# A change to a kernel

A Trainium2 kernel in Tile. Each change is traced through the code before it is run; then its result is given, and at the end why.

## The inputs

From the reference program:

~~~python
D_MODEL = 2048
BATCH = 1
SEQ = 1024
DEPTH = 1
DEC_BATCH = 1
DEC_SEQ = 512
PAST_LEN = 128
N_MEM = 256
DIL_PAIRS = ((128, 1), (512, 4), (2048, 16))
N_DIL = 3
A_HEADS = 4
A_HD = 128
A_WIDTH = A_HEADS * A_HD
B_HEADS = 8
Q_LORA = 512
KV_LORA = 512
D_NOPE = 128
D_ROPE = 64
D_V = 128
B_WIDTH = B_HEADS * D_V
ROPE_BASE = 10000.0
Q_BLOCK = 128
C_HEADS = 4
C_HD = 128
C_WIDTH = C_HEADS * C_HD
D_MIX = A_WIDTH + B_WIDTH + C_WIDTH
N_BUCKETS = 32
MAX_DISTANCE = 1024
EPS = 1e-6
NEG = -1e30
IN_SIZES = (N_DIL * A_WIDTH, A_WIDTH, A_WIDTH, A_WIDTH,
            Q_LORA, KV_LORA, D_ROPE, B_WIDTH,
            C_WIDTH, C_WIDTH)
D_IN = sum(IN_SIZES)
kernel_name = 'hybrid_dilated_mla_memory_encoder'
_drawn_inputs = setup_inputs
def setup_inputs(seed: int = 0) -> dict:
    key = jax.random.key(seed)
    ks = jax.random.split(key, 16)
    def w(k, shape, fan_in):
        return jax.random.normal(k, shape, jnp.float32) * (fan_in ** -0.5)
    def gain(k, dim):
        return 1.0 + 0.01 * jax.random.normal(k, (DEPTH, dim), jnp.float32)
    return {
        'x_prompt': jax.random.normal(ks[0], (BATCH, SEQ, D_MODEL), jnp.float32),
        'x_sample': jax.random.normal(ks[1], (DEC_BATCH, DEC_SEQ, D_MODEL), jnp.float32),
        'mem_prompt': jax.random.normal(ks[2], (BATCH, N_MEM, D_MODEL), jnp.float32),
        'mem_sample': jax.random.normal(ks[3], (DEC_BATCH, N_MEM, D_MODEL), jnp.float32),
        'pre_gain': gain(ks[4], D_MODEL),
        'w_in': w(ks[5], (DEPTH, D_MODEL, D_IN), D_MODEL),
        'q_gain': gain(ks[6], Q_LORA),
        'w_uq': w(ks[7], (DEPTH, Q_LORA, B_HEADS * (D_NOPE + D_ROPE)), Q_LORA),
        'kv_gain': gain(ks[8], KV_LORA),
        'w_ukv': w(ks[9], (DEPTH, KV_LORA, B_HEADS * (D_NOPE + D_V)), KV_LORA),
        'mem_gain': gain(ks[10], D_MODEL),
        'w_mem_kv': w(ks[11], (DEPTH, D_MODEL, 2 * C_WIDTH), D_MODEL),
        'w_out': w(ks[12], (DEPTH, D_MIX, D_MODEL), D_MIX),
        'post_gain': gain(ks[13], D_MODEL),
        'rel_bias': 0.5 * jax.random.normal(ks[14], (N_BUCKETS, N_DIL * A_HEADS), jnp.float32),
    }
def setup_inputs(seed=0):
    import zlib
    import numpy as np
    out = dict(_drawn_inputs(seed))
    spreads = {}
    factors = {'pre_gain': 4.446, 'q_gain': 8.0, 'kv_gain': 8.0, 'mem_gain': 8.0, 'post_gain': 7.833}
    for name, (base, spread) in spreads.items():
        noise = np.random.default_rng([zlib.crc32(name.encode()), seed]).standard_normal(out[name].shape)
        drawn = base * np.exp(spread * noise) if base else spread * noise
        out[name] = __import__('jax').numpy.asarray(drawn.astype(out[name].dtype))
    for name, factor in factors.items():
        out[name] = (out[name] * factor).astype(out[name].dtype)
    return out
~~~

## The kernel

This version passes the check below. Parts that the changes do not touch are left out, as marked.

~~~python
from contextlib import ExitStack
import numpy as np
import concourse.bass as bass
import concourse.tile as tile
from concourse import mybir
from concourse.masks import make_identity
from concourse._compat import with_exitstack
F32 = mybir.dt.float32
F32R = mybir.dt.float32r
AF = mybir.ActivationFunctionType
ALU = mybir.AluOpType
AX = mybir.AxisListType
# ... lines 13 to 16 left out
P = 128
D = 2048
NC_D = D // P
T_P, T_S = 1024, 512
NT = T_P + T_S
# ... lines 22 to 50 left out
class Timeline:
    def __init__(self):
        self.at = {}
    def put(self, step, fn, *args):
        self.at.setdefault(step, []).append((fn, args))
    def run(self, step):
        for fn, args in self.at.pop(step, []):
            fn(*args)
@with_exitstack
def hybrid_layer(ctx: ExitStack, tc: tile.TileContext, x_prompt, x_sample, mem_prompt, mem_sample,
# ... lines 61 to 63 left out
    w_in, w_uq, w_ukv, w_mem_kv, w_out = (w[0] for w in (w_in, w_uq, w_ukv, w_mem_kv, w_out))
    x_rows = lambda t: (x_prompt[0, t:t + P, :] if t < T_P else x_sample[0, t - T_P:t - T_P + P, :])
    y_rows = lambda t: (y_prompt[0, t:t + P, :] if t < T_P else y_sample[0, t - T_P:t - T_P + P, :])
    consts = ctx.enter_context(tc.tile_pool(name="consts", bufs=1))
    dram = ctx.enter_context(tc.tile_pool(name="scratch", bufs=1, space=DRAM))
    def pool(**kw):
        return tc.tile_pool(reuse_waits="tile", **kw)
    def scratch(name, shape):
        return dram.tile(list(shape), F32, name=name)
    qaT = [scratch(f"qaT{i}", (P, NT)) for i in range(12)]
    kaT = [scratch(f"kaT{i}", (P, NT)) for i in range(4)]
    agT = [scratch(f"agT{i}", (P, NT)) for i in range(4)]
    cT = {k: scratch(f"c{k}T", (512, NT)) for k in ("q", "kv")}
    krT = scratch("krT", (64, NT))
    ksT = scratch("ksT", (P, NT))
    bgT = [scratch(f"bgT{i}", (P, NT)) for i in range(8)]
    xqT = [scratch(f"xqT{i}", (2 * P, NT)) for i in range(4)]
    xgT = [scratch(f"xgT{i}", (P, NT)) for i in range(4)]
    va = scratch("va", (NT, 512))
    mkT = [scratch(f"mkT{i}", (2 * P, 2 * N_MEM)) for i in range(4)]
    mv = scratch("mv", (2, 2 * N_MEM, 512))
    qnT = [scratch(f"qnT{i}", (P, NT)) for i in range(8)]
    qrT = [scratch(f"qrT{i}", (P, NT)) for i in range(4)]
    knT = [scratch(f"knT{i}", (P, NT)) for i in range(8)]
    vb = [scratch(f"vb{i}", (NT, 256)) for i in range(4)]
# ... lines 89 to 94 stand in the diff
    make_identity(nc, ident)
    eps = consts.tile([P, 1], F32, name="eps")
    nc.vector.memset(eps, EPS)
    warm = consts.tile([P, 1], F32, name="warm")
    nc.scalar.activation(warm, eps, AF.Copy, scale=2.0)
    def gain_columns(name, g, n):
        t = consts.tile([P, n], F32, name=name)
        nc.sync.dma_start(t, g[0].rearrange("(c p) -> p c", p=P))
        return t
    def f(ap):
        return ap.bitcast(F32)
# ... lines 106 to 108 left out
    ps_m = low.enter_context(pool(name="ps_m", bufs=6, space=PSUM))
    ps_t = low.enter_context(pool(name="ps_t", bufs=2, space=PSUM))
    tail = ExitStack()
    sp = tail.enter_context(pool(name="sp", bufs=4, side="right"))
    with ExitStack() as ph:
        ap = {}
        for names in (("A11", "A12"), ("S3", "S2")):
            ap.update(dict.fromkeys(names, ph.enter_context(pool(name="operands" + names[0], bufs=1))))
        rp = ph.enter_context(pool(name="ring", bufs=7))
# ... lines 118 to 120 left out
        LEAD = 4
        steps, before, after = [], Timeline(), Timeline()
        def ring(name, *shape):
            return rp.tile([P] + list(shape), F32, tag="ring", name=name)
# ... lines 125 to 129 left out
            return sp.tile([P, 512], F32, tag="st", name="st")
        def store_parts(out, st, i):
            H = ep.tile([P, 512], F32R, tag="junk" + "vs"[i % 2], name="H")
# ... lines 133 to 136 left out
        def split_weights(shape, src, scale=1.0, engine=nc.vector):
            H = op.tile([P] + shape, F32R, tag="H", name="wH")
            L = op.tile([P] + shape, F32R, tag="L", name="wL")
# ... lines 140 to 146 left out
        def row_squares(x, parts, ss):
            for i, k, engine in parts:
                junk = ep.tile([P, 512], F32, tag="junk" + engine, name="junk")
# ... lines 150 to 164 left out
        OPS = ("A11", "A12", "S3", "S2", "A22", "S1", "S4")
        MI = 13
        MP = (4,30)
# ... lines 168 to 176 left out
        def mem_weights(col, k, c0=0, c1=4):
# ... lines 178 to 205 left out
            def prep():
                engine = nc.gpsimd if MP[0] <= c + col // 32 < MP[1] else nc.vector
                mem["op"].append(split_weights([512], mem["w", col, c // 4][:, c % 4, :], engine=engine))
            def run():
                if c == 0:
                    mem["acc"] = [product_bank() for _ in range(4)]
                wH, wL = mem["op"].pop(0)
                hH, hL = (t[:, c % 4, :] for t in mem["h", c // 4])
                for j, a in enumerate(mem["acc"]):
                    s = slice(P * j, P * j + P)
                    for i, (w, h) in enumerate(((wH, hH), (wH, hL), (wL, hH))):
                        lhsT, rhs = (w[:, s], h) if col == 0 else (h[:, s], w)
                        nc.tensor.matmul(a, lhsT=lhsT, rhs=rhs, start=(c == 0 and i == 0),
                                         stop=(c == NC_D - 1 and i == 2))
# ... lines 220 to 251 left out
        for col in (0, 512):
            for c in range(NC_D):
                steps.append(mem_step(col, c))
        X, R, A, ss, rc, rows = {}, {}, {}, {}, {}, {}
# ... lines 256 to 270 left out
            rows[b, t] = as_rows(rc[b, t], 2, stage() if b else ep.tile([P, 512], F32, tag="T3", name="rr", bufs=2))
# ... lines 272 to 291 left out
            return ap["A22"].tile([P, 8, 256], F32, tag=tag, name="h") if tag else place_ring(n)
        def place_ring(n):
            return ring("h", 8, 256)
        SUMS = {"S3": ("A11", "A21", -1), "S1": ("A21", "A22", 1), "S2": ("A22", "S3", -1), "S4": ("A12", "S2", -1)}
# ... lines 296 to 313 left out
        def pair(b, col, dest, finish, scale=1.0):
# ... lines 315 to 318 left out
            def load(k):
                B[k] = ring("w", 8, 256)
                nc.sync.dma_start(B[k], w_in[1024 * k:1024 * k + 1024, col:col + 256].rearrange("(c p) n -> p c n", p=P))
# ... lines 322 to 336 left out
                        T3[i] = ep.tile([P, 4, P], F32, tag="T3", name="T3", bufs=2)
# ... lines 338 to 340 left out
            def t3(i):
                T3[i] = ep.tile([P, 4, P], F32, tag="T3", name="T3", bufs=2)
                nc.gpsimd.tensor_sub(T3[i], block(1, 1, i), block(0, 1, i))
            def t1(i):
                nc.gpsimd.tensor_sub(block(0, 0, i), block(0, 1, i), block(0, 0, i))
            def t2(i):
                nc.gpsimd.tensor_sub(block(0, 1, i), block(1, 1, i), block(0, 0, i))
            def t4(i):
                nc.gpsimd.tensor_sub(block(1, 0, i), block(0, 1, i), block(1, 0, i))
            def prep(j, i):
                if b and j < 2:
                    src = B["first"][:, 8 * j + 4 * i:8 * j + 4 * i + 4, :]
                elif j == 2:
                    src = T3[i]
                else:
                    src = block(*((0, 0), (1, 0), None, (0, 1), (1, 0), (0, 0), (1, 1))[j], i)
                parts[j, i] = split_weights([4, P], src, scale)
            def run(j, i):
                if i == 0:
                    M[j] = product_bank()[:, :256]
                wH, wL = parts.pop((j, i))
                hH, hL = A[b, OPS[j]]
                for c in range(4):
                    for x, (w, h) in enumerate(((wH, hH), (wH, hL), (wL, hH))):
                        nc.tensor.matmul(M[j], lhsT=w[:, c, :], rhs=h[:, 4 * i + c, :], start=(i == c == x == 0),
                                         stop=(i == 1 and c == 3 and x == 2))
# ... lines 367 to 406 left out
            def finish(n, st):
                c = slice(512 * b, 512 * b + 512)
                if kind == "parts":
                    return store_parts((out[n][:P, c], out[n][P:, c]), st, n)
                if kind == "silu":
                    nc.scalar.activation(st, st, AF.Silu)
                nc.sync.dma_start(out[n][:, c], st)
# ... lines 414 to 425 left out
            def finish(n, st):
                got[n] = st
                if n:
                    for i in range(2):
                        before.put(now[0] + 2 + i, turn, i)
            return finish
        now = [0]
        def key_rope(b):
            t0 = len(steps)
            K, parts = {}, {}
            def load():
                K["w"] = ring("rw", NC_D, 64)
                nc.sync.dma_start(K["w"], w_in[:, C_KR:C_KR + 64].rearrange("(c p) n -> p c n", p=P))
            def change():
                nc.vector.tensor_sub(K["w"][:, 8:, :], K["w"][:, 8:, :], K["w"][:, :8, :])
            def prep(j, i):
                W = op.tile([P, 4, P], F32R, tag="H", name="rW")
                c = (0, 8, 8)[j] + 4 * i
                src = K["w"][:, c:c + 4, :]
                nc.scalar.copy(W[:, :, :64], src)
                nc.vector.tensor_sub(W[:, :, 64:], src, f(W[:, :, :64]))
                parts[j, i] = W
            def run(j, i):
# ... lines 449 to 451 left out
                for t, n in (((0, "A11"), (1, "S1")), ((0, "A12"),), ((1, "A22"),))[j]:
                    a = K["acc"][:, 256 * t:256 * t + 256]
                    hH, hL = A[b, n]
                    for c in range(4):
# ... lines 456 to 458 left out
                        nc.tensor.matmul(a[:64], lhsT=W[:, c, :64], rhs=hL[:, 4 * i + c, :], start=False, stop=last,
                                         skip_group_check=True)
            def leave():
                low, st = stage()[:64], stage()[:64]
                nc.scalar.copy(low, K["acc"][64:])
                nc.vector.tensor_add(st, K["acc"][:64], low)
                nc.sync.dma_start(krT[:, 512 * b:512 * b + 512], st)
# ... lines 466 to 471 left out
        CR, SQ = {}, {}
        def low_rank(b, kind, u):
# ... lines 474 to 477 left out
            def finish(n, st):
                low_rank_square(kind, st, u == n == 0)
                if u == n == 1:
                    before.put(now[0] + 4, low_rank_sums, kind)
                    before.put(now[0] + 8, low_rank_norm, b, kind)
            return dest, finish
        def low_rank_square(kind, s, first):
# ... lines 485 to 487 left out
            else:
                s2 = ep.tile([P, 512], F32, tag="junks", name="s2")
# ... lines 490 to 496 left out
            SQ[kind] = ep.tile([P, 4, 2], F32, tag="col", name="col", bufs=2)
            nc.scalar.activation(SQ[kind], pc[:, :8].rearrange("p (a b) -> p a b", b=2), AF.Sqrt, bias=eps, scale=1.0 / 512)
            nc.vector.reciprocal(SQ[kind], SQ[kind])
        def low_rank_norm(b, kind):
# ... lines 501 to 503 left out
            raw = CR[kind]
# ... lines 505 to 524 left out
        def hankel(g, off, parts, w):
            u = u_rows[g]
            return bass.AP(tensor=u.tensor, offset=u.offset + off, ap=[[1, parts], [U_LEN, 4], [1, w]])
        kinds = ((0, P, 256), (1, P, 256), (2, 64, P), (2, 32, P))
        def bias_load(k):
            g, blk, w = kinds[k]
            t = ring("hk", 2, 4, 256)
# ... lines 532 to 538 left out
                    q0 = P - blk - blk * i
                    nc.sync.dma_start(hk[q0:q0 + blk, :, blk * i:blk * i + blk], hankel(2, 192 - blk, blk, blk))
        def bias_turn(k, h):
            w = kinds[k][2]
            pb = turn_bank()
            nc.tensor.matmul(pb[:, :w], lhsT=BT["fl"], rhs=BT[k][:, 0, h, :w], start=True, stop=True)
# ... lines 545 to 550 stand in the diff
        def quarters(b, at, place, kept):
            for t in range(2):
                load, squares, inverse, turn, pace = at[t]
                for k in range(2):
                    before.put(load, x_load, b, t, k)
                    for i in range(2):
                        before.put(squares + pace * (2 * k + i) // 4, x_squares, b, t, k, i)
                before.put(inverse, x_inverse, b, t)
                before.put(turn - (2 if kept else 1), x_spread, b, t)
                for k in range(2):
                    for c in range(0, 8, 2):
                        before.put(turn + pace * (8 * k + c) // 8, x_turn, b, t, k, c, place)
                    if kept:
                        before.put(turn + pace * (k + 1), h_store, b, QUARTERS[t][k], QUARTERS[t][k])
        def operands(b, t0, splits):
# ... lines 566 to 568 left out
        def sums(b, t0, at, places, pace):
            for n in at:
                for i in range(2):
                    before.put(t0 + at[n] + pace * i, combine, b, n, places[n], i, nc.vector)
        quarters(0, ((8, 10, 12, 15, 2), (10, 13, 15, 18, 2)), place_first, False)
# ... lines 574 to 576 left out
        for b in range(3):
# ... lines 578 to 587 left out
            for u in range(2):
                pair(b, C_XQ + 256 * u, plain, store(xqT[2 * u:2 * u + 2], b, "parts"), A_SCALE)
# ... lines 590 to 599 left out
            end = len(steps)
            if b == 0:
                s = start + 6 + 14 * 5
                before.put(s, bias_fetch)
                for g in range(3):
                    before.put(s + 7 + 2 * g, bias_rows, g)
                for k in range(4):
# ... lines 607 to 612 stand in the diff
                HL, HC, HS, pace = ((6,7,8,20),(12,16,20,26),(16,20,24,30),2)
                for n, at in zip(("A11", "A21", "A22", "A12"), HL):
                    before.put(s + at, h_load, b + 1, n)
                places = {"S3": "A11", "S1": "A21", "S2": "A22", "S4": "A12"}
                sums(b + 1, s, dict(zip(places, HC)), places, pace)
                for n, at in zip(places, HS):
                    before.put(s + at, h_store, b + 1, n, places[n])
                for n, at in AL.items():
                    before.put(end - 14 + at, h_load, b + 1, n)
                operands(b + 1, end - 14, AT)
        n_steps, ready = len(steps), 0
        with tc.manual_schedule(engines=IN_ORDER):
            for t in range(-LEAD, n_steps):
                now[0] = t
                before.run(t)
                while ready < min(n_steps, t + (2 if t < 20 else LEAD) + 1):
                    steps[ready][0]()
                    ready += 1
                if t >= 0:
                    steps[t][1]()
                after.run(t)
        now[0] = n_steps
        last_leave = lambda rest=before, at=n_steps: rest.run(at)
    with ExitStack() as ph:
        lp = ph.enter_context(pool(name="lp", bufs=3))
# ... lines 638 to 641 left out
        def bank():
            return ps.tile([P, 512], F32, tag="acc", name="acc")
# ... lines 644 to 646 left out
        def fetch_c(kind, s):
            CN[kind, s] = []
            for c in range(0, 4, 2):
                raw = lp.tile([P, 2, 512], F32, tag="craw", name="craw", bufs=2)
# ... lines 651 to 653 left out
        def split_c(kind, s, engine):
            H, L = halves(cp.tile([P, 2, 4, 512], F32R, tag="c", name="c"))
# ... lines 656 to 660 left out
        W, RAW = {}, {}
        def fetch(key, src):
            raw = lp.tile([P, 4, P], F32, tag="sraw", name="sraw")
# ... lines 664 to 669 left out
        def split_w(key):
            H = lp.tile([P, 4, P], F32R, tag="sH", name="sH", bufs=2)
            L = lp.tile([P, 4, P], F32R, tag="sL", name="sL", bufs=2)
# ... lines 673 to 675 left out
        def up_block(kind, key, s, out, scale):
            wH, wL = W[key]
            H, L = CN[kind, s]
# ... lines 679 to 690 left out
            def leave():
                if key[0] == "qr":
                    return leave_rotated()
                st = sp.tile([P, 512], F32, tag="st", name="lst", bufs=2)
                if scale is None:
                    nc.vector.tensor_copy(st, a)
                else:
                    nc.vector.tensor_scalar(st, a, scale, None, op0=ALU.mult)
                nc.sync.dma_start(out[:, 512 * s:512 * s + 512], st)
# ... lines 700 to 707 left out
            st = sp.tile([P, 512], F32, tag="st", name="qrst", bufs=2)
# ... lines 709 to 752 left out
            def leave():
                st = sp.tile([P, 2, 256], F32, tag="st", name="lstv", bufs=2)
                nc.vector.tensor_copy(st, a.rearrange("p (a b) -> p a b", a=2))
                nc.sync.dma_start(vb[g][P * t:P * t + 2 * P, :].rearrange("(a p) e -> p a e", p=P), st)
# ... lines 757 to 771 left out
        order = [(i, s) for s in range(3) for i in range(2)] + [(i, s) for i in range(2, len(units)) for s in range(3)]
# ... lines 773 to 1021 left out
        before, after = Timeline(), Timeline()
# ... lines 1023 to 1082 left out
    with ExitStack() as ph:
        kp = ph.enter_context(pool(name="kp", bufs=6))
        parts = {n: ph.enter_context(pool(name=f"parts_{n}", bufs=2 + (n == "v"))) for n in "kvqr"}
        xc = ph.enter_context(pool(name="xc", bufs=2))
        bp = ph.enter_context(pool(name="bp", bufs=2))
        def bank(tag, bufs=1):
            return ps_b.tile([P, 512], F32, tag=tag, name=tag, bufs=bufs)
        KS, HD, RW = {}, {}, {}
        def fetch_key_rope(r, queue=nc.sync):
            t0, T = REQS[r]
            KS[r] = kp.tile([P, T], F32R, tag=f"ks{r}", name="ks", bufs=1)
            queue.dma_start(f(KS[r]), ksT[:, t0:t0 + T])
        def fetch(r, h, n, queue=nc.sync):
            t0, T = REQS[r]
            c = slice(t0, t0 + T)
            raw = kp.tile([P, T_P], F32, tag="raw", name="hraw", bufs=6)[:, :T]
# ... lines 1099 to 1107 left out
        def split(r, h, n, engine=nc.gpsimd):
            T = REQS[r][1]
            x = RW.pop((r, h, n))
            H = parts[n].tile([P, T_P], F32R, tag="H", name=n + "H")[:, :T]
            L = parts[n].tile([P, T_P], F32R, tag="L", name=n + "L")[:, :T]
# ... lines 1113 to 1157 left out
        O = {}
# ... lines 1159 to 1170 left out
                def leave():
                    c = slice(t0 + 512 * qb, t0 + 512 * qb + 512)
                    y = sp.tile([P, 512], F32, tag="y", name="y")
                    nc.vector.tensor_mul(y, o, GT.pop(u))
                    nc.sync.dma_start(yT[4 + h][:, c], y)
# ... lines 1176 to 1251 left out
        prep = Timeline()
        AT = ((-4, 1, 3, 5, 7), (-4, 0, 1, 2, 4))
        for j, hd in enumerate(heads[1:], 1):
            first = 4 * next(i for i, u in enumerate(units) if u[:2] == hd)
# ... lines 1256 to 1260 left out
        first = 4 * next(i for i, u in enumerate(units) if u[0] == 1)
        prep.put(first - 9, fetch_key_rope, 1)
        with tc.manual_schedule(engines=IN_ORDER):
# ... lines 1264 to 1271 left out
            low, tail = ExitStack(), ExitStack()
# ... lines 1273 to 1276 left out
            n_steps = 4 * len(units) + 6
# ... lines 1278 to 1280 left out
            for t in range(n_steps):
# ... lines 1282 to 1284 left out
                fn, args = mem_items[t - M0] if 0 <= t - M0 < len(mem_items) else (lambda: None, ())
# ... lines 1286 to 1300 left out
                if old:
                    n = REQS[old[0]][1] // P
                    for kc in range(j % 4 * n // 4, (j % 4 + 1) * n // 4):
                        chunks.append((old, kc) + turn(old, kc))
                if u:
                    exps(u + (k,), S, nm)
                if later and fn is mem_turn:
                    later = later() and None
                prep.run(t)
                chunks = [(o, kc) + rest(pp, H) for o, kc, pp, H in chunks]
# ... lines 1311 to 1313 left out
                    later()
                if u and k == 3:
                    fetch_gate(u)
                for c in waiting:
                    last_leave = weigh(*c)
                    if last_leave and t < n_steps - 1:
# ... lines 1320 to 1589 stand in the diff
def kernel(**inputs):
    import concourse.bacc as _bacc
    import concourse.tile as _tile
    from concourse import mybir as _mybir
    from concourse.bass_utils import run_bass_kernel_spmd as _run
    nc = _bacc.Bacc("TRN2", target_bir_lowering=False, num_devices=1)
# ... lines 1596 to 1598 left out
    for name, a in given:
        arrays[f"in_{name}_dram"] = a
        args.append(nc.dram_tensor(f"in_{name}_dram", a.shape, _mybir.dt.from_np(a.dtype), kind="ExternalInput").ap())
    for i, (shape, dtype) in enumerate(_OUTS):
        dt = _mybir.dt.from_np(np.dtype(dtype))
        args.append(nc.dram_tensor(f"out_{i}_dram", shape, dt, kind="ExternalOutput").ap())
# ... lines 1605 to 1607 left out
    return tuple(r.results[0][f"out_{i}_dram"] for i in range(len(_OUTS)))
~~~

## The check

Each version is built for the chip and then run in the instruction-level simulator with its race detector on. The run must end, and the outputs must be finite and agree with the reference within bounds. A version can fail by a data race, a semaphore race, a deadlock, NaN or inf, wrong values, a read of memory that it has not written, or a refusal by the build. The simulator fills memory that was never written with NaN and refuses most reads of bytes that still belong to an earlier tile. Tile gives a tile its slot at its first write; tiles of one tag take their slots in the order in which the code first writes them, while other ready work may be reordered; a deadlock over slots is found when the kernel is built. The race detector takes semaphore waits and drains, with what follows from them, as order. Queue order serves between TensorE's matmuls and transposes, except in the row-tile case below; on another engine it does not order a compute instruction's write after an earlier compute instruction's read, whatever the distance. It also counts as data races, when nothing orders them, two engines on one PSUM bank and 32-partition quadrant, reads included; two matmuls from different row tiles of one tiling mode into one bank and quadrant; and two Pool instructions in which different Q7 cores both read or both write the same 16 partitions, the cores being counted from each operand's start partition. A wait on an engine's compute instruction covers its earlier compute instructions. Most reads of SBUF or PSUM bytes last written under another tensor's name are refused, padding included.

## Change 1, to the kernel above

~~~diff
--- before.py
+++ after.py
@@ -89,6 +89,7 @@
     yT4 = [scratch(f"yT{i}", (4 * P, NT)) for i in range(4)]
     yT = [yT4[i // 4][P * (i % 4):P * (i % 4) + P, :] for i in range(16)]
     z_all = scratch("z", (NT, D))
+    WO = [[scratch(f"wo{n}{cb}", (P, 8 * 512)) for n in range(4)] for cb in range(2)]
     biasT = [scratch(f"biasT{i}", (P, 4, w)) for i, w in enumerate((256, 256, P, P))]
     u_rows = [scratch(f"u{g}", (4, U_LEN)) for g in range(3)]
     ident = consts.tile([P, P], F32, name="ident")
@@ -545,6 +546,32 @@
             nc.vector.tensor_copy(BT[k][:, 1, h, :w], pb[:, :w])
             if h == 3:
                 nc.sync.dma_start(biasT[k], BT[k][:, 1, :, :w])
+        def out_load(cb, c):
+            WOT[cb, c] = t = ring("wo", 2, 1024)
+            for k in range(2):
+                r = 1024 * k + P * c
+                nc.sync.dma_start(t[:, k, :], w_out[r:r + P, 1024 * cb:1024 * cb + 1024])
+            if c % 4 == 0:
+                WOT[cb, "t3"] = ring("wo3", 4, 512)
+        def out_sums(cb, c, i):
+            lo, hi = slice(0, 512), slice(512, 1024)
+            t, t3 = WOT[cb, c], WOT[cb, "t3"][:, c % 4, :]
+            sub = nc.gpsimd.tensor_sub
+            if i == 0:
+                sub(t3, t[:, 1, hi], t[:, 0, hi])
+            elif i == 1:
+                sub(t[:, 0, lo], t[:, 0, hi], t[:, 0, lo])
+            elif i == 2:
+                sub(t[:, 0, hi], t[:, 1, hi], t[:, 0, lo])
+            else:
+                sub(t[:, 1, lo], t[:, 1, lo], t[:, 0, hi])
+        def out_store(cb, c):
+            t = WOT.pop((cb, c))
+            for n, src in ((0, t[:, 0, :512]), (1, t[:, 0, 512:]), (3, t[:, 1, :512])):
+                nc.sync.dma_start(WO[cb][n][:, 512 * c:512 * c + 512], src)
+            if c % 4 == 3:
+                nc.sync.dma_start(WO[cb][2][:, 512 * c - 1536:512 * c + 512], WOT[cb, "t3"].rearrange("p c n -> p (c n)"))
+        WOT = {}
         AT={"A11": 2, "A12": 4, "S3": 6, "S2": 8, "A22": 13, "S1": 15, "S4": 17}
         LP=(("A12",1),("S3",1),("S2",1),("A22",1),("S1",1))
         AL={"A11": -5, "A12": -3, "S3": 0, "S2": 2, "A22": 8, "S1": 9, "S4": 11}
@@ -607,6 +634,13 @@
                     before.put(s + 14 + 14 * k, bias_load, k)
                     for h in range(4):
                         before.put(s + 20 + 14 * k + h, bias_turn, k, h)
+            if b == 2:
+                for i in range(16):
+                    s = start + 20 + 18 * i
+                    before.put(s, out_load, i // 8, i % 8)
+                    for k in range(4):
+                        before.put(s + 7 + 2 * k, out_sums, i // 8, i % 8, k)
+                    before.put(s + 15, out_store, i // 8, i % 8)
             if b < 2:
                 quarters(b + 1, [(s, s + 5, s + 9, s + 14, 4) for s in (end - 9 * 14, end - 6 * 14)], place_ring, True)
                 s = end - 56
@@ -1320,270 +1354,226 @@
                         last_leave()
                 waiting = chunks
     with ExitStack() as ph:
-        slots = {0: ph.enter_context(pool(name="operands0", bufs=1))}
-        lp = ph.enter_context(pool(name="parts_l", bufs=5))
-        t3p = ph.enter_context(pool(name="sums", bufs=2))
-        gp = ph.enter_context(pool(name="gain", bufs=2))
-        slots[3] = ph.enter_context(pool(name="operands3", bufs=1))
-        hp = ph.enter_context(pool(name="parts_h", bufs=5))
-        zp = ph.enter_context(pool(name="zp", bufs=4))
-        rp = ph.enter_context(pool(name="raws", bufs=6))
-        wp = ph.enter_context(pool(name="quarters", bufs=6))
+        wp = ph.enter_context(pool(name="w_raw", bufs=5))
+        hp = ph.enter_context(pool(name="w_parts", bufs=3))
+        yp = ph.enter_context(pool(name="y_raw", bufs=5))
+        zp = ph.enter_context(pool(name="z_out", bufs=6))
+        slots = {0: ph.enter_context(pool(name="slot0", bufs=1))}
+        gp = ph.enter_context(pool(name="stats", bufs=1))
+        LEAD, HT, NQ = 2, 768, 6
+        before, after = Timeline(), Timeline()
+        A, RAW, WR, WS, BK, AT_, Z = {}, {}, {}, {}, {}, {}, {}
+        S2 = gp.tile([P, 2 * NQ, 4], F32, name="zss")
+        INV = gp.tile([P, 2 * NQ], F32, name="zinv")
+        rooted = gp.tile([P, 2 * NQ], F32, name="zroot")
+        part = {n: [scratch(f"z{n}{cb}", (HT, 512)) for cb in range(2)] for n in "aUW"}
+        s2_raw = scratch("s2raw", (8 * P, HT))
+        def y_load(n, c):
+            t, k = {"A11": (0, 0), "A12": (0, 1), "A21": (1, 0), "A22": (1, 1)}[n]
+            i = 8 * k + c
+            RAW[n, c] = yp.tile([P, HT], F32, tag="y", name="y")
+            nc.sync.dma_start(RAW[n, c], yT[i][:, HT * t:HT * t + HT])
+        def y_sum(out, x, y, c, sign=-1):
+            o = RAW[x if sign > 0 else y, c]
+            (nc.gpsimd.tensor_add if sign > 0 else nc.gpsimd.tensor_sub)(o, RAW[x, c], RAW[y, c])
+            RAW[out, c] = o
+        def y_split(n, slot, c, engine=nc.vector):
+            A[n, c] = slots[slot].tile([P, 2, HT], F32R, tag=f"s{slot}{c}", name=n)
+            H, L = A[n, c][:, 0], A[n, c][:, 1]
+            nc.scalar.copy(H, RAW[n, c])
+            engine.tensor_sub(L, RAW[n, c], f(H))
+        def s2_store(c):
+            nc.sync.dma_start(s2_raw[P * c:P * c + P, :], RAW["S2", c])
+        def s2_load(c):
+            RAW["S2", c] = yp.tile([P, HT], F32, tag="y", name="y")
+            nc.sync.dma_start(RAW["S2", c], s2_raw[P * c:P * c + P, :])
+        def w_source(j, cb, c):
+            if j in (0, 1, 6):
+                r = P * c + 1024 * (j > 0)
+                col = 1024 * cb + 512 * (j == 6)
+                return w_out[r:r + P, col:col + 512]
+            return WO[cb][{2: 2, 3: 0, 4: 1, 5: 3}[j]][:, 512 * c:512 * c + 512]
+        def w_load(s):
+            j, cb, c = order[s]
+            WR[s] = wp.tile([P, 512], F32, tag="w", name="w")
+            nc.sync.dma_start(WR[s], w_source(j, cb, c))
+        def w_split(s):
+            j, cb, c = order[s]
+            if s >= n_steps - 8:
+                t = slots[1].tile([P, 2, 512], F32R, tag=f"s1{c}", name="wHL")
+            else:
+                t = hp.tile([P, 2, 512], F32R, tag="w", name="wHL")
+            nc.scalar.copy(t[:, 0], WR[s])
+            nc.vector.tensor_sub(t[:, 1], WR.pop(s), f(t[:, 0]))
+            WS[s] = t
         OPS = ("A11", "A12", "S3", "S1", "S2", "A22", "S4")
-        LEAD, n_b = 4, NT // 512
-        AB = ((-13,0,6,12),(-20,-10,0,10),(-20,-10,0,10))
-        AL = 5
-        AS = {"A11": 0, "A12": 1, "A22": 2, "S3": 3, "S1": 4, "S2": 5, "S4": 7}
-        A0 = {"A11": 0, "A12": 1, "A22": 2, "S3": 8, "S1": 9, "S2": 13, "S4": 15}
-        AM = {"S3": 1, "S1": 2, "S2": 3, "S4": 4}
-        LP = ()
-        steps, before, after = [], Timeline(), Timeline()
-        A, R, G, S2, INV = {}, {}, {}, {}, {}
-        def raw(name):
-            return rp.tile([P, 2, 512], F32, tag="raw", name=name)
-        def y_load(b, s, queue=nc.sync):
-            for k in range(2):
-                t = raw("y")
-                R[b, s, f"A1{k + 1}"], R[b, s, f"A2{k + 1}"] = t[:, :, :256], t[:, :, 256:]
-                c = 2 * s % 4
-                queue.dma_start(t, yT4[2 * k + s // 2][P * c:P * c + 2 * P, 512 * b:512 * b + 512].rearrange(
-                    "(c p) t -> p c t", p=P))
-        SUMS = {"S3": ("A11", "A21", -1), "S1": ("A21", "A22", 1), "S2": ("A22", "S3", -1), "S4": ("A12", "S2", -1)}
-        def y_sum(b, s, n, engine):
-            x, y, sign = SUMS[n]
-            R[b, s, n] = R[b, s, x]
-            (engine.tensor_add if sign > 0 else engine.tensor_sub)(R[b, s, x], R[b, s, x], R[b, s, y])
-        def y_split(b, s, n, engine):
-            t = slots[s].tile([P, 2, 2, 256], F32R, tag=f"{n}{s}", name=n)
-            nc.scalar.copy(t[:, 0], R[b, s, n])
-            engine.tensor_sub(t[:, 1], R[b, s, n], f(t[:, 0]))
-            A[b, s, n] = t[:, 0], t[:, 1]
-        def rows_of(b, h):
-            t0 = 512 * b + 256 * h
+        FIRST = {0: 0, 1: 1, 2: 2, 3: 4, 4: 4, 5: 2, 6: 4}
+        def product(s, q):
+            j, cb, c = order[s]
+            if c == 0 and FIRST[j] == j:
+                BK[q] = ps.tile([P, 512], F32, tag="acc", name="acc")
+            y, w = A[OPS[j], c], WS[s]
+            t = slice(P * q, P * q + P)
+            for x, (a, b) in enumerate(((0, 0), (1, 0), (0, 1))):
+                nc.tensor.matmul(BK[q], lhsT=y[:, a, t], rhs=w[:, b], start=(c == 0 and x == 0 and FIRST[j] == j),
+                                 stop=(c == 7 and x == 2), skip_group_check=True)
+        def rows_of(t, q):
+            t0 = HT * t + P * q
             x, y = (x_prompt, y_prompt) if t0 < T_P else (x_sample, y_sample)
             t0 -= 0 if t0 < T_P else T_P
-            return tuple(v[0, t0:t0 + 256].rearrange("(q p) n -> p q n", p=P) for v in (x, y))
-        def z_rows(b, h):
-            return z_all[512 * b + 256 * h:512 * b + 256 * h + 256].rearrange("(q p) n -> p q n", p=P)
-        def squares(b, t, k, src):
-            if b not in S2:
-                S2[b] = zp.tile([P, 4, 5], F32, tag="zss", name="zss", bufs=2)
-                nc.vector.memset(S2[b], 0.0)
-            junk = gp.tile([P, 512], F32, tag="junk", name="junk", bufs=1)[:, :src.shape[-1]]
-            nc.scalar.activation(junk, src, AF.Square, accum_out=S2[b][:, t, k:k + 1])
-        def root(b, t, n):
-            s1 = zp.tile([P, n], F32, tag="zs1", name="zs1", bufs=4)
-            nc.vector.tensor_reduce(s1, S2[b][:, t:t + n, :], axis=AX.X, op=ALU.add)
-            nc.scalar.activation(s1, s1, AF.Sqrt, bias=eps, scale=1.0 / D)
-            for i in range(n):
-                INV[b, t + i] = s1[:, i:i + 1]
-            G["s1", b, t] = s1
-        def inverse(b, t):
-            s1 = G.pop(("s1", b, t))
-            nc.vector.reciprocal(s1, s1)
-        def finish_load(b, h, cb, make=raw):
-            c = slice(512 * cb, 512 * cb + 512)
-            z, x = make("z") if cb < 3 or make is raw else None, make("x")
-            if z is not None:
-                nc.sync.dma_start(z, z_rows(b, h)[:, :, c])
-            nc.sync.dma_start(x, rows_of(b, h)[0][:, :, c])
-            G[b, h, cb, "xz"] = x, z
-        def finish_rows(b, h, cb):
-            x, z = G[b, h, cb, "xz"]
-            for q in range(2):
-                nc.vector.scalar_tensor_tensor(z[:, q, :], z[:, q, :], INV[b, 2 * h + q], x[:, q, :], op0=ALU.mult,
-                                               op1=ALU.add)
-        def finish_store(b, h, cb):
-            nc.sync.dma_start(rows_of(b, h)[1][:, :, 512 * cb:512 * cb + 512], G.pop((b, h, cb, "xz"))[1])
-        def columns(b, cb):
-            t0 = len(steps)
-            final = b == n_b - 1 and cb == 3
-            order = [(s, j) for s in range(4) for j in range(7)]
-            if final:
-                order = [(s, j) for j in (0, 2, 3, 4, 5, 1, 6) for s in range(4)]
-            place = {sj: t0 + i for i, sj in enumerate(order)}
-            B, T3, M, O, parts = {}, {}, {}, {}, {}
-            def load(s, queue=nc.sync):
-                for k in range(2):
-                    t = raw("w") if t0 == s == 0 or final and s > 1 else wp.tile([P, 2, 512], F32, tag="w", name="w")
-                    B[k, 0, s], B[k, 1, s] = t[:, :, :256], t[:, :, 256:]
-                    r = 1024 * k + 256 * s
-                    queue.dma_start(t, w_out[r:r + 256, 512 * cb:512 * cb + 512].rearrange("(c p) n -> p c n", p=P))
-            def load_gain():
-                G[b, cb] = gp.tile([P, 512], F32, tag="gain", name="gain")
-                nc.sync.dma_start(G[b, cb], bass.AP(tensor=post_gain.tensor, offset=post_gain.offset + 512 * cb,
-                                                    ap=[[0, P], [1, 512]]))
-            def t3(s):
-                T3[s] = t3p.tile([P, 2, 256], F32, tag="T3", name="T3")
-                nc.gpsimd.tensor_sub(T3[s], B[1, 1, s], B[0, 1, s])
-            def t1(s):
-                nc.gpsimd.tensor_sub(B[0, 0, s], B[0, 1, s], B[0, 0, s])
-            def t2(s):
-                nc.gpsimd.tensor_sub(B[0, 1, s], B[1, 1, s], B[0, 0, s])
-            def t4(s):
-                to = (0, 1, s) if final else (1, 0, s)
-                nc.gpsimd.tensor_sub(B[to], B[0, 1, s], B[1, 0, s])
-            def prep(s, j):
-                src = T3[s] if j == 2 else B[((0, 0), (1, 0), None, (0, 0), (0, 1), (int(not final), int(final)), (1, 1))[j] + (s,)]
-                H = hp.tile([P, 2, 256], F32R, tag="wH", name="wH")
-                L = lp.tile([P, 2, 256], F32R, tag="wL", name="wL")
-                nc.scalar.copy(H, src)
-                nc.vector.tensor_sub(L, src, f(H))
-                parts[s, j] = H, L
-            def product(m, q, s, j, first):
-                wH, wL = parts[s, j]
-                yH, yL = A[b, s, OPS[j]]
-                for c in range(2):
-                    for x, (a, w) in enumerate(((yH, wH), (yH, wL), (yL, wH))):
-                        nc.tensor.matmul(m, lhsT=a[:, c, P * q:P * q + P], rhs=w[:, c, :], start=(first and c == x == 0),
-                                         stop=(s == 3 and c == 1 and x == 2), skip_group_check=True)
-            def bank():
-                return ps.tile([P, 2, 256], F32, tag="acc", name="acc")
-            def run(s, j):
-                if final and j == 6:
-                    if s == 3:
-                        for q in range(2):
-                            M[j, q] = bank()[:, 0, :]
-                            for n in range(4):
-                                product(M[j, q], q, n, j, n == 0)
-                            tail_rows(q)
-                    return
-                if s == 0:
-                    M[j] = bank()
-                for q in range(2):
-                    product(M[j][:, q, :], q, s, j, s == q == 0)
-            lo, hi = slice(0, 256), slice(256, 512)
-            def leave(j):
-                add, sub = nc.vector.tensor_add, nc.vector.tensor_sub
-                if j == 0:
-                    O[0], O[1] = (zp.tile([P, 2, 512], F32, tag="z", name="z") for _ in range(2))
-                    nc.scalar.copy(O[1][:, :, lo], M[0])
-                    if final:
-                        nc.scalar.copy(O[0][:, :, lo], M[0])
-                elif j == 1:
-                    add(O[0][:, :, lo], O[0 if final else 1][:, :, lo], M[1])
-                elif j == 4:
-                    add(O[1][:, :, lo], O[1][:, :, lo], M[4])
-                    add(O[0][:, :, hi], O[1][:, :, lo], M[3])
-                elif j == 4.5:
-                    add(O[1][:, :, hi], O[0][:, :, hi], M[2])
-                    add(O[1][:, :, lo], O[1][:, :, lo], M[2])
-                elif j == 5:
-                    sub(O[1][:, :, lo], O[1][:, :, lo], M[5])
-                elif j == 6:
-                    add(O[0][:, :, hi], O[0][:, :, hi], M[6])
-            def rows_squares(h):
-                for q in range(2):
-                    squares(b, 2 * h + q, cb, O[h][:, q, :])
-            def gained(h, c=slice(0, 512), engine=nc.vector):
-                for q in range(2):
-                    engine.tensor_mul(O[h][:, q, c], O[h][:, q, c], G[b, cb][:, c])
-                if not final:
-                    nc.sync.dma_start(z_rows(b, h)[:, :, 512 * cb:512 * cb + 512], O[h])
-            def tail_tile(name):
-                s, n = G["tail"].pop(0)
-                return slots[s].tile([P, 2, 512], F32, tag=f"{n}{s}", name="tail")
-            def tail_piece(h, q, k, pool):
-                x, z = G[b, h, k, "xz"]
-                x, z, s1 = x[:, q, :], (O[h] if k == 3 else z)[:, q, :], INV[b, 2 * h + q]
-                if pool:
-                    nc.scalar.activation(z, z, AF.Copy, scale=s1)
-                    nc.gpsimd.tensor_add(z, z, x)
-                else:
-                    nc.vector.scalar_tensor_tensor(z, z, s1, x, op0=ALU.mult, op1=ALU.add)
-            def tail_store(h, k, q=slice(0, 2)):
-                z = O[h] if k == 3 else G[b, h, k, "xz"][1]
-                nc.sync.dma_start(rows_of(b, h)[1][:, q, 512 * k:512 * k + 512], z[:, q, :])
-            def tail_early():
-                for q in range(2):
-                    squares(b, q, cb, O[0][:, q, lo])
-                gained(0, lo, nc.gpsimd)
-            def tail_first():
-                root(b, 2, 2)
-                gained(1)
-                inverse(b, 2)
-            def tail_hi(k):
-                for q in range(2):
-                    tail_piece(1, q, k, k == 1)
-                tail_store(1, k)
-            def tail_rows(q):
-                o = O[0][:, q, hi]
-                nc.vector.tensor_add(o, o, M[6, q])
-                squares(b, q, 4, o)
-                nc.vector.tensor_mul(o, o, G[b, cb][:, hi])
-                if q:
-                    tail_lo(0, (3,))
-                root(b, q, 1)
-                inverse(b, q)
-                tail_lo(q, (1, 0, 2, 3) if q else (1, 0, 2))
-            def tail_lo(q, ks):
-                for k in ks:
-                    tail_piece(0, q, k, k == 1)
-                for k in sorted(ks, key=lambda k: k == 1):
-                    tail_store(0, k, q)
-            for s in range(4):
-                before.put(place[s, 0] + YW, load, s, *([nc.gpsimd] if t0 == s == 0 else []))
-                for j, o, fn in ((2, YT[0], t3), (3, YT[1], t1), (4, YT[2], t2), (5, YT[3], t4)):
-                    after.put(place[s, j] + o, fn, s)
-            before.put(t0 + 4, load_gain)
-            for s, j in order:
-                steps.append((lambda s=s, j=j: prep(s, j), lambda s=s, j=j: run(s, j)))
-            for j, at in ((0, 1), (1, 1), (4, 2), (4.5, 3), (5, 3 - 2 * final)):
-                before.put(place[3, int(j)] + at, leave, j)
-            if final:
-                after.put(place[3, 5] + 1, rows_squares, 1)
-                after.put(place[3, 5] + 2, tail_first)
-                for k, at in ((0, 3), (2, 4), (1, 5), (3, 6)):
-                    after.put(place[3, 5] + at, tail_hi, k)
-                after.put(place[3, 1] + 2, tail_early)
-                G["tail"] = [(s, n) for n in ("A11", "S3", "S1", "S2") for s in range(4)]
-                for i, (h, k) in enumerate((h, k) for h in (1, 0) for k in range(4)):
-                    before.put(t0 + (5, 6, 9, 10, 13, 14, 17, 18)[i], finish_load, b, h, k, tail_tile)
+            return x[0, t0:t0 + P], y[0, t0:t0 + P]
+        def load_part(n, cb, q):
+            Z[n, cb, q] = (yp if n != "a" else ap_).tile([P, 512], F32, tag="y" if n != "a" else f"a{q}", name="z" + n)
+            nc.sync.dma_start(Z[n, cb, q], part[n][cb][P * q:P * q + P, :])
+        def load_gain(k):
+            g = gp.tile([P, 512], F32, tag="gain", name="gain", bufs=2)
+            nc.sync.dma_start(g, bass.AP(tensor=post_gain.tensor, offset=post_gain.offset + 512 * k, ap=[[0, P], [1, 512]]))
+            Z["gain", k] = g
+        def squares(t, q, k, src):
+            junk = gp.tile([P, 512], F32, tag="junk", name="junk")
+            nc.scalar.activation(junk, src, AF.Square, accum_out=S2[:, NQ * t + q, k:k + 1])
+        def keep(t, q, k, st):
+            squares(t, q, k, st)
+            nc.vector.tensor_mul(st, st, Z["gain", k])
+            if (t, k) != (1, 2):
+                nc.sync.dma_start(z_all[HT * t + P * q:HT * t + P * q + P, 512 * k:512 * k + 512], st)
+        def leave(s, q):
+            j, cb, c = order[s]
+            st = zp.tile([P, 512], F32, tag="z", name="z")
+            lo, hi = 2 * cb, 2 * cb + 1
+            if j in (0, 1):
+                nc.scalar.copy(st, BK[q])
+                if j:
+                    keep(0, q, lo, st)
             else:
-                for fn, at in enumerate(YE):
-                    before.put(place[3, 6] + at, *((leave, 6), (rows_squares, 1), (rows_squares, 0), (gained, 1), (gained, 0))[fn])
-        YE = (2,4,5,6,8)
-        YW = -14
-        YT = (-7,-6,-6,-6)
-        YF_ALL = (None,(30,8,10),(26,5,10))
-        for b in range(n_b):
-            start = len(steps)
-            for s in range(4):
-                at = start + AB[b][s]
-                before.put(at - AL, y_load, b, s, *([nc.gpsimd] if b == s == 0 else []))
-                for n in AS:
-                    before.put(at + (AS if b or s else A0)[n], y_split, b, s, n, nc.gpsimd if (s, n) in LP else nc.vector)
-                for n in AM:
-                    before.put(at + AM[n], y_sum, b, s, n, nc.gpsimd)
-            for cb in range(4):
-                columns(b, cb)
-            if b:
-                YF = YF_ALL[b]
-                before.put(start + YF[0] - 3, root, b - 1, 0, 4)
-                before.put(start + YF[0], inverse, b - 1, 0)
-                for k in range(8):
-                    s = start + YF[0] + YF[1] * k
-                    before.put(s, finish_load, b - 1, k // 4, k % 4)
-                    before.put(s + YF[2], finish_rows, b - 1, k // 4, k % 4)
-                    before.put(s + YF[2] + 2, finish_store, b - 1, k // 4, k % 4)
-        n_steps, ready = len(steps), 0
+                part_in = Z["a" if j in (3, 4, 6) else "W" if j == 2 else "U", cb, q]
+                nc.vector.tensor_add(st, part_in, BK[q])
+                if j in (2, 5, 6):
+                    keep(j != 6, q, lo if j == 5 else hi, st)
+            if j in (0, 3, 4):
+                nc.sync.dma_start(part[{0: "a", 4: "U", 3: "W"}[j]][cb][P * q:P * q + P, :], st)
+            return st
+        def inverse(t, q, n):
+            s = slice(NQ * t + q, NQ * t + q + n)
+            nc.vector.tensor_reduce(rooted[:, s], S2[:, s, :], axis=AX.X, op=ALU.add)
+            nc.scalar.activation(rooted[:, s], rooted[:, s], AF.Sqrt, bias=eps, scale=1.0 / D)
+            nc.vector.reciprocal(INV[:, s], rooted[:, s])
+        COLS = ((0, 1024, 0), (1536, 2048, 1024))
+        def finish_load(t, q, tags):
+            z, x = (slots[int(n[1])].tile([P, 1536], F32, tag=n, name="tail") for n in tags)
+            rest = yp.tile([P, 512], F32, tag="y", name="rest")
+            r = slice(HT * t + P * q, HT * t + P * q + P)
+            for a, b, o in COLS:
+                nc.sync.dma_start(z[:, o:o + b - a], z_all[r, a:b])
+                nc.sync.dma_start(x[:, o:o + b - a], rows_of(t, q)[0][:, a:b])
+            nc.sync.dma_start(rest, rows_of(t, q)[0][:, 1024:1536])
+            if t == 0:
+                st = zp.tile([P, 512], F32, tag="z", name="zr")
+                nc.sync.dma_start(st, z_all[r, 1024:1536])
+                Z["own", t, q] = st
+            Z["fin", t, q] = z, x, rest
+        def finish(t, q, split=False):
+            z, x, rest = Z.pop(("fin", t, q))
+            own, v = Z.pop(("own", t, q)), INV[:, NQ * t + q:NQ * t + q + 1]
+            out = rows_of(t, q)[1]
+            stt = nc.vector.scalar_tensor_tensor
+            if split:
+                u = slice(1024, 1536)
+                nc.scalar.activation(z[:, u], z[:, u], AF.Copy, scale=v)
+                nc.gpsimd.tensor_add(z[:, u], z[:, u], x[:, u])
+                stt(own, own, v, rest, op0=ALU.mult, op1=ALU.add)
+                nc.sync.dma_start(out[:, 1024:1536], own)
+                u = slice(0, 1024)
+                stt(z[:, u], z[:, u], v, x[:, u], op0=ALU.mult, op1=ALU.add)
+            else:
+                stt(own, own, v, rest, op0=ALU.mult, op1=ALU.add)
+                nc.sync.dma_start(out[:, 1024:1536], own)
+                stt(z, z, v, x, op0=ALU.mult, op1=ALU.add)
+            for a, b, o in COLS:
+                nc.sync.dma_start(out[:, a:b], z[:, o:o + b - a])
+        order = [(j, cb, c) for js in ((0, 1), (4, 3, 6), (2, 5)) for cb in range(2) for j in js for c in range(8)]
+        n_steps = len(order)
+        at = {x: i for i, x in enumerate(order)}
+        for s in range(n_steps):
+            before.put(max(s - 5, -8 + s // 2), w_load, s)
+            before.put(s - LEAD, w_split, s)
+        for c in range(8):
+            for n, slot, first in (("A11", 0, at[0, 0, c]), ("A12", 1, at[1, 0, c])):
+                before.put(first - 4, y_load, n, c)
+                before.put(first - 2, y_split, n, slot, c)
+            s = 9 + 2 * c
+            for i, n in enumerate(("A11", "A21", "A22")):
+                before.put(s, y_load, n, c)
+            before.put(s + 1, y_sum, "S3", "A11", "A21", c)
+            before.put(s + 2, y_sum, "S2", "A22", "S3", c)
+            before.put(s + 3, lambda c=c: RAW.__setitem__(("S2", c), RAW["S2", c]))
+            before.put(s + 3, y_split, "S2", 2, c)
+            before.put(s + 3, s2_store, c)
+            s = at[0, 1, c]
+            before.put(s + 1, y_load, "A21", c)
+            before.put(s + 1, y_load, "A22", c)
+            before.put(s + 3, y_sum, "S1", "A21", "A22", c, 1)
+            before.put(s + 4, y_split, "S1", 0, c)
+            s = at[1, 1, c] + 3
+            before.put(s, y_load, "A12", c)
+            before.put(s, s2_load, c)
+            before.put(s + 2, y_sum, "S4", "A12", "S2", c)
+            before.put(s + 3, y_split, "S4", 1, c)
+            s = at[4, 1, c] + 3
+            before.put(s, y_load, "A11", c)
+            before.put(s, y_load, "A21", c)
+            before.put(s + 2, y_sum, "S3", "A11", "A21", c)
+            before.put(s + 3, y_split, "S3", 2, c)
+            s = at[3, 1, c] + 5
+            before.put(s, y_load, "A22", c)
+            before.put(s + 2, y_split, "A22", 0, c)
+        for cb in range(2):
+            for q in range(NQ):
+                before.put(at[4, cb, 1 + q // 2], load_part, "a", cb, q)
+                before.put(at[2, cb, 4 + q // 2], load_part, "W", cb, q)
+                before.put(at[5, cb, 4 + q // 2], load_part, "U", cb, q)
+            for j, k in ((1, 2 * cb), (6, 2 * cb + 1), (2, 2 * cb + 1), (5, 2 * cb)):
+                before.put(at[j, cb, 2], load_gain, k)
+        s = at[2, 0, 0]
+        before.put(s + 1, inverse, 0, 0, NQ)
+        for q in range(NQ):
+            tags = [f"s1{2 * (q % 4) + i}" for i in range(2)]
+            before.put(s + 1 + 2 * q, finish_load, 0, q, tags)
+            before.put(s + 4 + 2 * q, finish, 0, q)
+            tags = [f"s2{2 * (q % 4) + i}" for i in range(2)]
+            if q < 4:
+                before.put(at[5, 1, 0] - 7 + 2 * q, finish_load, 1, q, tags)
         with tc.manual_schedule(engines=IN_ORDER):
-            for t in range(-24, n_steps + 1):
+            for t in range(-8, n_steps - 7):
                 if t == -2:
                     last_leave()
                 if t == 0:
                     low.close()
                     tail.close()
                     for s in (1, 2):
-                        slots[s] = ph.enter_context(pool(name=f"operands{s}", bufs=1))
+                        slots[s] = ph.enter_context(pool(name=f"slot{s}", bufs=1))
+                    ap_ = ph.enter_context(pool(name="a_in", bufs=1))
                     ps = ph.enter_context(pool(name="ps4", bufs=8, space=PSUM))
                 before.run(t)
-                while ready < min(n_steps, t + LEAD + 1):
-                    steps[ready][0]()
-                    ready += 1
-                if 0 <= t < n_steps:
-                    steps[t][1]()
+                if 0 <= t < n_steps - 8:
+                    c = order[t][2]
+                    for q in range(NQ):
+                        product(t, q)
+                        if c == 7:
+                            leave(t, q)
                 after.run(t)
+            for t in range(n_steps - 7, n_steps + 20):
+                before.run(t)
+            done = None
+            for q in range(NQ):
+                for t in range(n_steps - 8, n_steps):
+                    product(t, q)
+                st = leave(n_steps - 1, q)
+                Z["own", 1, q] = st
+                inverse(1, q, 1)
+                finish(1, q, q == NQ - 1)
+                if q < 2:
+                    finish_load(1, q + 4, [f"s2{2 * q + i}" for i in range(2)])
 _INS = ['x_prompt', 'x_sample', 'mem_prompt', 'mem_sample', 'pre_gain', 'w_in', 'q_gain', 'w_uq', 'kv_gain', 'w_ukv',
         'mem_gain', 'w_mem_kv', 'w_out', 'post_gain', 'rel_bias']
 _OUTS = [((1, T_P, D), 'float32'), ((1, T_S, D), 'float32')]
~~~

### Trace

1. The diff, hunk by hunk.
 - Hunk 1 adds DRAM scratch `WO[cb][n]`, eight tensors of [128, 4096] F32.
 - Hunk 2 adds `out_load`, `out_sums` and `out_store`: ring tiles [128,2,1024] and [128,4,512] in tag "ring", Pool subtractions, and stores to `WO`.
 - Hunk 3 schedules sixteen such items during b == 2, one per 18 steps.
 - Hunk 4 replaces the last phase. Its pools are w_raw, w_parts, y_raw, z_out, slot0, stats, slot1, slot2, a_in and ps4. It uses 768-row halves, six PSUM banks, `FIRST` groups, and scratch `part` and `s2_raw`.

2. Ring shape. "wo" is 2*1024*4 = 8192 bytes and "wo3" is 4*512*4 = 8192, equal to `ring("w", 8, 256)`, so the tag does not grow. "wo3" is first written at `out_sums(.., c, 0)`, seven steps after its load item, and is last read by the store at c = 3, 7, 11 or 15. One ring slot is then held for about 62 steps, and a "wo" slot for about 15. With seven slots some remain for the `pair` loads. The exact budget depends on steps left out.

3. Weight sums. T3 = B22 - B12. i = 1 gives T1 = B12 - B11 in [0,lo]. i = 2 gives T2 = B22 - T1 in [0,hi], after T3 and T1 have used B12. i = 3 gives B21 - T2 in [1,lo]. The stores send n 0, 1, 3 and 2 to WO. `{2: 2, 3: 0, 4: 1, 5: 3}` reads T3 for product 2, T1 for 3, T2 for 4 and T4 for 5. These match. The operands are SBUF F32 on Pool, which is legal there. Columns 512c to 512c+512 are written for c = 0..7, and "wo3" covers 512c-1536 to 512c+512 at c = 3 and 7, so every WO byte is written before its `w_load`.

4. Left operand. S3 = A11 - A21 is written over `RAW["A21"]`, and S2 = A22 - S3 over `RAW["A22"]`. Later S1 = A21 + A22 uses fresh loads, and S4 = A12 - S2 uses `s2_load`, stored by `s2_store` beforehand. The signs agree with products 2, 4, 3 and 6. `RAW.__setitem__` of S2 to itself does nothing.

5. Is every element of S2 (zss) written before `tensor_reduce`? For t = 0, j = 1 writes k = 0 and 2, and j = 6 writes k = 1 and 3. For t = 1, j = 2 writes k = 1 and 3, and j = 5 writes k = 0 and 2. All four columns exist without a memset. `inverse(0, 0, 6)` is queued at `at[2,0,0] + 1`, after the last j = 6 leave.

6. Accumulation groups. `BK[q]` is renewed only where `c == 0 and FIRST[j] == j`.
 - Products 4, 3, 6: renewed at 4 only. U = a + M4, W = a + M4 + M3, C12 adds M6. This is right.
 - Products 2, 5: renewed at 2. C22 = W + M2 and C21 = U + M2 + M5, with T4 negated, which is right.
 - Products 0, 1: `FIRST` holds `0: 0, 1: 1`. At (1, cb, 0) a new bank is taken with start true, so the bank holds M1 alone.

7. Does `leave` add M0 back for j = 1? The code is `if j in (0, 1): nc.scalar.copy(st, BK[q])` and then `if j: keep(0, q, lo, st)`. M0 went to `part["a"]`, and `load_part("a", ...)` first runs at `at[4, cb, 1]`. Nothing adds it to C11. Rows 0 to 767, columns 0-511 and 1024-1535, would therefore hold A12*B21 instead of A11*B11 + A12*B21, and their squares also corrupt the root of every column of those rows. The values are finite and wrong, if the kernel builds.

8. PSUM space. ps4 has eight bufs of one bank each; six are live and `leave` reads each bank at c == 7. The next group's first two banks are free, and the rest follow the leaves. `low.close()` precedes `ps4`, as the old code had it. Product order per q gives the copies their banks in code order. No cycle appears here.

9. SBUF space, bytes per partition, with all these pools open from t = 0 to the end of the phase:
 - w_raw: 5 * 2048 = 10240.
 - w_parts: 3 * (2*512*4) = 12288.
 - y_raw: 5 * (768*4) = 15360.
 - z_out: 6 * 2048 = 12288.
 - slot0: eight tags `s0{c}`, each 2*768*4 = 6144, gives 49152.
 - stats: gain 2*2048, junk 2048, zss 192, zinv and zroot 48 each (64 padded), gives 6464.
 - slot1 and slot2: 49152 each, 98304. `s2{c}` gets all eight tags from S2, `s1{c}` from A12.
 - a_in: tags a0..a5, 2048 each, 12288.
 Sum: 10240 + 12288 + 15360 + 12288 = 50176; + 49152 = 99328; + 6464 = 105792; + 98304 = 204096; + 12288 = 216384.

10. Against the limit. The Trainium skill's SBUF page gives 224 KiB active less 16 KiB of DMA-descriptor scratch, about 208 KiB, or 212992 bytes. The new sum exceeds it by 3392 bytes before the outer `consts` pool (ident alone 512) is counted.

11. Is the limit consistent with the replaced phase? Four operand pools of 7 * 4096 give 114688; parts_l 10240, sums 4096, gain 6144, parts_h 10240, zp 16384 plus about 320, raws 24576, quarters 24576. The total is 211264, and with ident and a few small columns stays just under 212992. The passing code fits and the new one does not. The `Bacc` call printed sets no other scratch size; the lines that build the context (1605 to 1607) are left out.

12. Could any pool be closed first? slot1, slot2 and a_in enter `ph` at t == 0, beside the six pools entered at its head, and nothing leaves `ph` until the end. `low` and `tail` close just before, so they add nothing. Sharing between pools has no line.

13. The tail. `finish_load` for q = 4 and 5 of t = 1 reuses s20..s23 after `finish(1, q)` for q = 0 and 1, in code order. `s1` tags hold the last eight weight tiles of 4096 bytes in 6144-byte slots, after the t = 0 finishes. These are dependency matters which Tile serialises, with no growth in size.

14. Weighing. The space overrun is met at build and holds on every schedule. The missing M0 of step 7 would be certain wrong values but is reached only if the build accepts the pools. The overrun is only a few KiB against a limit stated as approximate, so wrong values is the strong second. The forecast is a refusal for lack of SBUF.

Verdict before the run: the build refuses it (chance of passing: 2 in 100).

### Result

The version was refused by the build.

~~~text
ValueError: Not enough space for pool "a_in" with 12 kb per partition, max_allocated=0 in MemoryType.SB. There was 7.78125 kb per partition left
  Pool allocated at kernel.py:1555
  line 1596, in kernel: hybrid_layer(tc, *args)
~~~

## Trying a fix

Steps 9 and 10 found it: "a_in" asks 12 KB with 7.78125 left, so 4320 bytes are missing. Three raw weights live at once and one gain at a time, so "w_raw" and "gain" can return 6144. Step 7's lost M0 needs `FIRST[1]` to be 0.

~~~diff
--- before.py
+++ after.py
@@ -1355,5 +1355,5 @@
                 waiting = chunks
     with ExitStack() as ph:
-        wp = ph.enter_context(pool(name="w_raw", bufs=5))
+        wp = ph.enter_context(pool(name="w_raw", bufs=3))
         hp = ph.enter_context(pool(name="w_parts", bufs=3))
         yp = ph.enter_context(pool(name="y_raw", bufs=5))
@@ -1408,5 +1408,5 @@
             WS[s] = t
         OPS = ("A11", "A12", "S3", "S1", "S2", "A22", "S4")
-        FIRST = {0: 0, 1: 1, 2: 2, 3: 4, 4: 4, 5: 2, 6: 4}
+        FIRST = {0: 0, 1: 0, 2: 2, 3: 4, 4: 4, 5: 2, 6: 4}
         def product(s, q):
             j, cb, c = order[s]
@@ -1424,8 +1424,8 @@
             return x[0, t0:t0 + P], y[0, t0:t0 + P]
         def load_part(n, cb, q):
-            Z[n, cb, q] = (yp if n != "a" else ap_).tile([P, 512], F32, tag="y" if n != "a" else f"a{q}", name="z" + n)
+            Z[n, cb, q] = ap_.tile([P, 512], F32, tag=f"a{q}", name="z" + n)
             nc.sync.dma_start(Z[n, cb, q], part[n][cb][P * q:P * q + P, :])
         def load_gain(k):
-            g = gp.tile([P, 512], F32, tag="gain", name="gain", bufs=2)
+            g = gp.tile([P, 512], F32, tag="gain", name="gain", bufs=1)
             nc.sync.dma_start(g, bass.AP(tensor=post_gain.tensor, offset=post_gain.offset + 512 * k, ap=[[0, P], [1, 512]]))
             Z["gain", k] = g
@@ -1543,5 +1543,5 @@
             tags = [f"s2{2 * (q % 4) + i}" for i in range(2)]
             if q < 4:
-                before.put(at[5, 1, 0] - 7 + 2 * q, finish_load, 1, q, tags)
+                before.put(at[5, 1, 0] + 2 * q, finish_load, 1, q, tags)
         with tc.manual_schedule(engines=IN_ORDER):
             for t in range(-8, n_steps - 7):
~~~

The pools then fit with 1824 bytes over, and C11 accumulates onto M0. Two hidden faults are mended as well: six W parts beside `rest` in five "y" slots could lock, so they use the idle "a_in" tags, and `finish_load` for t = 1 read columns 1536 to 2047 of `z_all` before step 103 stored them. The "y" slots stay tight around steps 17 to 24, and the ring's budget rests on left-out lines. Chance of passing: 68 in 100.

The patched version passed the check.

The run confirms that the pools fit and the outputs agree; the patched version was not run on a chip. It cures the space fault. The lost M0 and the early `z_all` loads are plain in the code, but no run tested these hunks or the "a_in" tags alone. It gives up two spare raw weight tiles, the second gain tile and earlier tail loads for t = 1. Cutting `w_parts` from three buffers to two would return 4096 bytes, which alone is less than the 4320 missing, and all three are live at once: a part is split two steps before its product.

## Why change 1 failed

The rule is capacity: pools open together must fit in one partition. The limit is that of the Trainium skill's SBUF page, and the refusal comes from the build. `low` and `tail` are closed just before and give no more. The replaced phase came to 211264 bytes by step 11, 212192 with the 928 held outside the phase, and so fitted.

On a chip. The build refuses this version, so no program exists and nothing reaches a chip.

The trace in hindsight. Steps 9 and 10 decided it: their 3392 bytes over the limit, plus the 928 held outside the phase, give the 4320 missing. The refusal agrees with the limit that step 14 called approximate; the 928 are what is left when that limit is taken as 212992.

Step 4 is false in "S2 = A22 - S3 over `RAW["A22"]`": `o = RAW[x if sign > 0 else y, c]` with sign -1 takes y, so S2 overwrites `RAW["S3"]`, the A21 tile. Step 2's "c = 3, 7, 11 or 15" holds only for the item number i: `out_store` gets c = i % 8, so its c is 3 or 7.

Step 7's fault stands in the printed lines, though no run showed it; in the patched version `FIRST` has `1: 0`, so product 1 adds onto product 0's bank. The trace missed that `finish_load` for t = 1, at steps 97 to 103, read columns of `z_all` that the leaves of step 103 store. It also left the "y" slots uncounted over time.

The refusal settled none of the ring, PSUM and ordering doubts of steps 2, 8 and 13. The passing run settles them for the patched version. Step 2's ring budget and step 11's context lines rested on left-out code.

To carry over. When a phase's pools are replaced, add every pool open together in bytes, including those entered later on the same stack and the outer constants. Compare with about 208 KiB per partition, and use the replaced phase's sum to see how little slack there was. A refusal over space hides later faults: check every load against the step that stores its bytes before the next run.
